# A change to a kernel

A Trainium2 kernel in Tile. Each change is traced through the code before it is run; then its result is given, and at the end why.

## The inputs

From the reference program:

~~~python
D_MODEL = 1024
BATCH = 1
SEQ = 1024
DEPTH = 2
GRID_W = 64
CTX_LEN = 256
EPS = 1e-6
CONV_W = 3
SSD_HEADS = 8
SSD_HEAD_DIM = 64
SSD_GROUPS = 2
SSD_STATE = 64
SSD_CHUNK = 128
SSD_HPG = SSD_HEADS // SSD_GROUPS
SSD_INNER = SSD_HEADS * SSD_HEAD_DIM
SSD_CONV_DIM = SSD_INNER + 2 * SSD_GROUPS * SSD_STATE
NA_HEADS = 4
NA_HEAD_DIM = 64
NA_INNER = NA_HEADS * NA_HEAD_DIM
NA_ROWS = 8
NA_COLS = 16
NA_QBLOCK = 16
NA_KBLOCK = NA_QBLOCK + NA_COLS
HG_HEADS = 4
HG_KDIM = 64
HG_VDIM = 64
HG_K = HG_HEADS * HG_KDIM
HG_V = HG_HEADS * HG_VDIM
HG_CHUNK = 64
D_MIX = SSD_INNER + NA_INNER + HG_V
D_FF = 2816
IN_WIDTHS = (SSD_INNER, SSD_CONV_DIM, 2 * SSD_HEADS, 3 * NA_INNER, HG_K, 2 * HG_K, HG_V, HG_V)
D_IN = sum(IN_WIDTHS)
kernel_name = 'hybrid_ssd_natten_hgrn2_dit'
_first_inputs = setup_inputs
_narrow_inputs = setup_inputs
~~~

The reference program's inputs, by name, type and shape:

~~~text
x: float32 [1, 1024, 1024]
c: float32 [1, 1024]
ctx: float32 [1, 256, 1024]
c_ctx: float32 [1024]
ada_w: float32 [2, 1024, 6144]
ada_b: float32 [2, 6144]
norm_mix_pre: float32 [2, 1024]
norm_mix_post: float32 [2, 1024]
norm_ffn_pre: float32 [2, 1024]
norm_ffn_post: float32 [2, 1024]
w_in: float32 [2, 1024, 3344]
ssd_conv_w: float32 [2, 3, 768]
ssd_conv_b: float32 [2, 768]
ssd_dt_bias: float32 [2, 2, 8]
ssd_a_log: float32 [2, 2, 8]
ssd_d: float32 [2, 8]
ssd_norm: float32 [2, 512]
na_rpb: float32 [2, 4, 15, 31]
hg_lb_logits: float32 [2, 256]
hg_norm: float32 [2, 64]
w_out: float32 [2, 1024, 1024]
ffn_w_up: float32 [2, 1024, 5632]
ffn_conv_w: float32 [2, 3, 2816]
ffn_conv_b: float32 [2, 2816]
ffn_w_down: float32 [2, 2816, 1024]
~~~

## The kernel

This version passes the check below. Parts that the changes do not touch are left out, as marked.

~~~python
from contextlib import ExitStack
import numpy as np
import concourse.bass as bass
import concourse.tile as tile
from concourse import mybir
F32 = mybir.dt.float32
F32R = mybir.dt.float32r
BF16 = mybir.dt.bfloat16
I32 = mybir.dt.int32
U8T = mybir.dt.uint8
AF = mybir.ActivationFunctionType
ALU = mybir.AluOpType
DM = 1024
# ... lines 14 to 17 left out
KT = DM // 128
# ... lines 19 to 105 left out
ADA_RUN = 2
class Kern:
# ... lines 108 to 113 left out
        self.sb = es.enter_context(tc.tile_pool(name="sb", bufs=1))
        self.ps = es.enter_context(tc.tile_pool(name="ps", bufs=1, space=P))
        self.dr = es.enter_context(tc.tile_pool(name="dr", bufs=1, space=bass.MemoryType.DRAM))
    BUFS = {"U": 10, "F": 10, "D": 3, "wr": 4, "w": 4, "S": 8, "E": 3, "O": 1}
    PB = {"g": 2, "m": 6}
    def t(self, tag, shape, dt=F32, name="t"):
        self.n += 1
        return self.sb.tile(list(shape), dt, tag=tag, name=f"{tag}_{name}{self.n}", bufs=self.BUFS[tag])
# ... lines 122 to 197 left out
            ("scb", 6, A["ssd_conv_b"][l].rearrange("(a b) -> a b", b=128)),
            ("sn", 4, A["ssd_norm"][l].rearrange("(a b) -> a b", b=128)),
        ):
            self.dma(r[o:o + k, :], src)
            names[nm] = o
            o += k
        hn = A["hg_norm"][l]
        for i in range(2):
            self.dma(r[o:o + 1, 64 * i:64 * i + 64], hn.unsqueeze(0))
        names["hgn"] = o
        o += 1
        pp = self.p("m")
        self.tr(pp[:, 0:o], r[0:o, :])
        ca = self.c([128, 45], name="colA", bufs=2)
        self.vcopy(ca, pp[:, 0:o])
        r2 = self.t("S", [128, 128], name="rowsB")
        self.dma(r2[0:66, :], A["ffn_conv_w"][l].rearrange("k (a b) -> (k a) b", b=128))
        self.dma(r2[66:88, :], A["ffn_conv_b"][l].rearrange("(a b) -> a b", b=128))
        pp = self.p("m")
        self.tr(pp[:, 0:88], r2[0:88, :])
        cb = self.c([128, 88], name="colB", bufs=2)
        self.vcopy(cb, pp[:, 0:88])
        C = {k: ca[:, v:v + {"nmp": 8, "nfp": 8, "scw": 18, "scb": 6, "sn": 4, "hgn": 1}[k]]
             for k, v in names.items()}
        half = self.c([128, 24], name="scwh", bufs=2)
        self.ts(half, ca[:, names["scw"]:names["scw"] + 24], 0.5)
        C["scwh"], C["scbh"] = half[:, 0:18], half[:, 18:24]
        half = self.c([128, 5], name="snh", bufs=2)
        self.ts(half, ca[:, names["sn"]:names["sn"] + 5], 0.5)
        C["snh"], C["hgnh"] = half[:, 0:4], half[:, 4:5]
        C["fcw"], C["fcb"] = cb[:, 0:66], cb[:, 66:88]
        dtb = self.c([128, 16], name="dtb", bufs=2)
        self.dma(dtb, self.bcast_rows(A["ssd_dt_bias"][l].rearrange("a b -> (a b)"), 16))
        an = self.c([128, 16], name="an", bufs=2)
        self.dma(an, self.bcast_rows(A["ssd_a_log"][l].rearrange("a b -> (a b)"), 16))
        self.act(an, an, AF.Exp)
        self.ts(an, an, -1.0)
        C["dtb"], C["an"] = dtb, an
        db = self.t("S", [128, 8], name="sdb")
        self.dma(db, self.bcast_rows(A["ssd_d"][l], 8))
        sd = self.c([128, 4], name="sdc", bufs=2)
        for i in range(2):
            self.vcopy(sd[64 * i:64 * i + 64, :],
                       db[64 * i:64 * i + 64, :].rearrange("p (a b) -> p a b", b=2)[:, :, i])
        C["sd"] = sd
        return C
    def lower_bounds(self):
        r = self.t("S", [4, 128], name="rowsL")
        self.dma(r, self.A["hg_lb_logits"].rearrange("l (a b) -> (l a) b", b=128))
        pp = self.p("m")
        self.tr(pp[:, 0:4], r)
        x = self.c([128, 4], name="lbx")
        self.vcopy(x, pp[:, 0:4])
        m = self.c([128, 2], name="lbm")
        self.tt(m, x[:, 0:2], x[:, 2:4], ALU.max)
        self.tt(x[:, 0:2], x[:, 0:2], m, ALU.subtract)
        self.tt(x[:, 2:4], x[:, 2:4], m, ALU.subtract)
        self.act(x, x, AF.Exp)
        self.tt(m, x[:, 0:2], x[:, 2:4], ALU.add)
        self.nc.vector.reciprocal(m, m)
        self.tt(x[:, 0:2], x[:, 0:2], m, ALU.mult)
        self.tt(x[:, 2:4], x[:, 2:4], m, ALU.mult)
        self.lb = self.c([128, 2, 2], name="lb")
        self.tt(self.lb[:, 0, :], x[:, 0:2], x[:, 0:2], ALU.subtract)
        self.tt(m, x[:, 0:2], x[:, 2:4], ALU.add)
        self.tt(self.lb[:, 1, :], m, x[:, 0:2], ALU.subtract)
        self.olb = self.c([128, 2, 2], name="olb")
        self.ts(self.olb, self.lb, -1.0, 1.0, ALU.mult, ALU.add)
        self.holb = self.c([128, 2, 2], name="holb")
        self.ts(self.holb, self.olb, 0.5)
    def cond(self):
        r = self.t("S", [16, 128], name="rowsC")
        self.dma(r[0:8, :], self.A["c"].rearrange("o (a b) -> (o a) b", b=128))
        self.dma(r[8:16, :], self.A["c_ctx"].rearrange("(a b) -> a b", b=128))
        pp = self.p("m")
        self.tr(pp[:, 0:16], r)
        x = self.t("E", [128, 16], name="cx")
        self.vcopy(x, pp[:, 0:16])
        s = self.t("E", [128, 16], name="csg")
        self.act(s, x, AF.Sigmoid)
# ... lines 278 to 299 stand in the diff
        def go():
            pp = self.adaP[l, i]
            k = self.adaN.get((l, i), 0)
            self.adaN[l, i] = k + 1
            for a in range(4):
                self.mm(pp[32 * a:32 * a + 2, cs], self.scol[:, kt, :], w[:, a, :], start=(k % KT == 0),
                        stop=(k % KT == KT - 1))
            if k == 4 * KT - 1:
                self.ada_store(l, i)
        self.ada_pend.append(go)
    def first_mod(self):
        A = self.A
        sc = self.t("E", [128, KT, 32], name="scol")
        self.nc.gpsimd.memset(sc, 0.0)
        self.vcopy(sc[:, :, 0:2], self.scol)
        r = self.t("S", [24, 128], name="rowsM")
        pp = self.p("m")
        for kt in range(KT):
            w = self.t("U", [128, 4, 512], name="aw")
            self.dma(w, A["ada_w"][0][128 * kt:128 * kt + 128, 0:2048].rearrange("p (a b) -> p a b", b=512))
            for q in range(4):
                self.mm(pp[32 * q:32 * q + 32, :], sc[:, kt, :], w[:, q, :], start=(kt == 0), stop=(kt == KT - 1))
            if kt == 0:
                self.dma(r[0:16, :], A["ada_b"][0][0:2048].rearrange("(a b) -> a b", b=128))
                self.dma(r[16:24, :], A["norm_mix_pre"][0].rearrange("(a b) -> a b", b=128))
                pr = self.p("m")
                self.tr(pr[:, 0:24], r)
                bw = self.t("E", [128, 24], name="bw")
                self.vcopy(bw, pr[:, 0:24])
        v = self.t("S", [128, 512], name="am")
        self.vcopy(v, pp)
        pt = self.p("m")
        for k in range(4):
            self.tr(pt[:, 128 * k:128 * k + 128], v[:, 128 * k:128 * k + 128])
        x = self.c([128, 2, 2, 8], name="modc", bufs=3)
        for who in range(2):
            for s in range(2):
                a = pt.rearrange("p (k s q w) -> p w s q k", k=4, s=2, q=2)[:, who, s]
                f = lambda a: a.rearrange("p (q k) -> p q k", q=2)
                self.tt(f(x[:, who, s, :]), a, f(bw[:, 8 * s:8 * s + 8]), ALU.add)
            self.stt(x[:, who, 1, :], x[:, who, 1, :], 1.0, bw[:, 16:24], ALU.add, ALU.mult)
        return x
    def ada_store(self, l, i):
        pp = self.adaP.pop((l, i))
        b = self.t("E", [128, 512], name="ab")
        for q in range(4):
            c0 = 2048 * i + 512 * q
            src = self.A["ada_b"][l][c0:c0 + 512]
            self.dma(b[32 * q:32 * q + 2, :],
                     bass.AP(tensor=src.tensor, offset=src.offset, ap=[[0, 2]] + [list(x) for x in src.ap]))
        for q in range(4):
            qs = slice(32 * q, 32 * q + 2)
            self.tt(b[qs], b[qs], pp[qs], ALU.add)
            c0 = 2048 * i + 512 * q
            self.dma(self.adaD[l][:, c0:c0 + 512], b[32 * q:32 * q + 2, :])
    def mod_cols(self, l, sec, w):
        r = self.t("S", [32, 128], name="rowsM")
        self.dma(r, bass.AP(tensor=self.adaD[l][:, :].tensor, offset=self.adaD[l][:, sec * DM:].offset,
                            ap=[[6 * DM, 2], [128, 16], [1, 128]]))
        pp = self.p("m")
        self.tr(pp[:, 0:32], r)
        x = self.c([128, 2, 2, 8], name="modc", bufs=3)
        self.vcopy(x.rearrange("p a b c -> p (a b c)"), pp[:, 0:32])
        for a in range(2):
            self.ts(x[:, a, 1, :], x[:, a, 1, :], 1.0, op0=ALU.add)
            self.tt(x[:, a, 1, :], x[:, a, 1, :], w, ALU.mult)
        return x
    def gate_rows(self, l, sec, wpost, need_ctx, tag):
        gates = {0: self.t("F", [128, DM], name="gate")}
        if tag == "U":
            w = self.t("U", [128, 4, 512], name="wpost")
            if need_ctx:
                gates[1] = w[:, 2:4, :].rearrange("p a b -> p (a b)")
            w = [w[:, q, :] for q in range(2)]
        else:
            w = [self.t(tag, [128, 512], name="wpost") for q in range(2)]
            if need_ctx:
                gates[1] = self.t("F", [128, DM], name="gate")
        for q in range(2):
            self.dma(w[q], self.bcast_rows(wpost[512 * q:512 * q + 512], 512))
        for who in sorted(gates, reverse=True):
            g = gates[who]
            self.dma(g, self.bcast_rows(self.adaD[l][who, sec * DM:(sec + 1) * DM], DM))
# ... lines 383 to 417 left out
    def xn_to_u(self, b, xns, mod, u=None, o0=0, keep=None):
# ... lines 419 to 421 left out
        for ft in range(KT):
# ... lines 423 to 454 left out
    def post(self, acc, blocks, h_in, h_out, gates, mod, hold, keep=None):
# ... lines 456 to 460 left out
        def fetch():
            if not todo:
                return
            tts = todo.pop(0)
# ... lines 465 to 506 left out
        def second(p):
# ... lines 508 to 511 left out
            self.xn_to_u(b, halves.pop(p), mod, U[b], 128 * tt - BLK[b][0], keep)
# ... lines 513 to 515 left out
    def load_w(self, src, rows, cols, split_eng="a", tag="w"):
# ... lines 517 to 520 left out
        for r0 in range(0, rows, step):
            raw = self.t("wr", [128, step, cols], name="wr")
# ... lines 523 to 525 left out
    def gemm(self, out, W, u, b, c0=0, c1=128, o=0, n=None):
# ... lines 527 to 530 left out
        for w, hl in seq:
            for kt in range(KT):
                self.mm(out, w[:, kt, c0:c1], u[b][hl][kt][:, ts_], start=(k == 0), stop=(k == 3 * KT - 1))
                k += 1
        self.ada_tick()
    def gemm_cols(self, l, u, col, blocks, evict, w="w_in"):
        W = self.load_w(self.A[w][l][:, col:col + 128], KT, 128)
# ... lines 538 to 542 left out
    def gemm_pair(self, l, u, cols, blocks, evicts):
        W = [self.load_w(self.A["w_in"][l][:, c:c + 128], KT, 128) for c in cols]
# ... lines 545 to 550 left out
    def load_wt(self, l, pieces, tags):
        cw = sum(w for _, w in pieces)
        Ws = []
        for g in range(2):
            H = self.t(tags[g], [128, 4, cw], F32R, name="wtH")
            L = self.t(tags[g], [128, 4, cw], F32R, name="wtL")
            for k in range(4):
                raw = self.t("wr", [128, cw], name="wrt")
# ... lines 559 to 566 left out
    def gemm_tok(self, u, tt, W, evict):
# ... lines 568 to 572 left out
        for wi, hl in ((0, "H"), (0, "L"), (1, "H")):
            for kt in range(KT):
                self.mm(pp, u[b][hl][kt][:, o:o + 128], Ws[kt // 4][wi][:, kt % 4, :], start=(n == 0), stop=(n == 23))
                n += 1
        evict(tt, pp)
    def hg_in(self, l, u, pr):
# ... lines 579 to 582 left out
        for d in range(2):
            def ev(b, pp, d=d):
                t0, n = BLK[b]
                s = self.t("E", [128, 512], name="sg")[:, 0:n]
# ... lines 587 to 593 left out
        def evq(b, pp):
            t0, n = BLK[b]
            s = self.t("E", [128, 512], name="sg")[:, 0:n]
# ... lines 597 to 600 left out
    def hg_body(self, l, pr, ins, clo):
# ... lines 602 to 704 left out
        for g in groups:
# ... lines 706 to 708 left out
            with self.tc.high_priority():
                for st in range(3):
                    for ci, c in enumerate(g):
                        tsl = slice(128 * c, 128 * c + 128)
                        first, last = (st, ci) == (0, 0), (st, ci) == (2, len(g) - 1)
                        for h in range(2):
                            hp = slice(64 * h, 64 * h + 64)
                            o = ph[h][hp, 128 * ci:128 * ci + 128]
                            if st == 0:
                                self.mm(o, V[:, c, 64 * h:64 * h + 64], Wm[:, h, c, :], start=first, stop=last)
                            else:
                                self.mm(o, St[hp, c, st - 1, :], ZQ[hp, 2 - st, tsl], start=first, stop=last)
# ... lines 721 to 757 left out
    def silu_ev(self, dst):
        def ev(b, pp):
            t0, n = BLK[b]
            s = self.t("E", [128, 512], name="sg")[:, 0:n]
# ... lines 762 to 878 left out
        tiles = [0, 1] + ([2 + x for x in range(max(0, j - 1), min(7, j + 1) + 1)] if j >= 0 else [])
# ... lines 880 to 889 left out
    def na_body(self, pr, qk, need_ctx):
# ... lines 891 to 896 left out
        for n in range(len(units) + lag + 2):
# ... lines 898 to 904 left out
            if 0 <= k < len(units):
                j = units[k][0]
                PT[k] = self.na_transpose(P.pop(k), 2 if j < 0 else min(7, j + 1) - max(0, j - 1) + 3)
            k = n - lag - 1
            if 0 <= k < len(units) and k % 2:
                with self.tc.high_priority():
                    self.na_out(pr, V, units[k][0], [PT.pop(k - 1), PT.pop(k)], out)
# ... lines 912 to 1037 left out
    def ssd_x(self, l, u, C, B, dtp):
        Bt, Us = self.t("F", [128, NT, 128], name="Bt"), {}
        todo = self.ssd_b_steps(B, Bt)
        def some(n):
            for _ in range(min(n, len(todo))):
                todo.pop(0)()
# ... lines 1044 to 1066 left out
    def ssd_x_steps(self, l, j, x, Bt, Us, dtp):
# ... lines 1068 to 1085 left out
        def sums(gi):
            g = groups[gi]
            k = len(g)
            s = tok.pop(gi).rearrange("p (a h k) -> p a h k", h=2, k=64)
            pu = self.p("m")
            xw = []
            for d in range(2):
                xw.append(self.t("E", [128, 512], name="xw")[:, 0:128 * k])
# ... lines 1094 to 1148 left out
    def ssd_weights(self, Cm, c, g, u, r, cs):
# ... lines 1150 to 1152 left out
        for d in range(2):
# ... lines 1154 to 1156 left out
            e = self.t("S", [128, 4, 128], name="E")
# ... lines 1158 to 1192 left out
    def ssd_body(self, B, Cm, rows, cols, C, clo, ms, done):
# ... lines 1194 to 1203 left out
        for n, (c, g) in enumerate(units):
# ... lines 1205 to 1208 left out
            with self.tc.high_priority():
                self.ssd_outputs(g, L[c][0], W.pop(n), Y[c])
            if g == 1:
                self.ssd_gate(C, c, L[c][1], Y.pop(c))
            elif c - 1 in L:
                self.ssd_squares(c - 1, L.pop(c - 1)[1], ms)
                done(c - 1)
        yield 3.0
        self.ssd_squares(NT - 1, L.pop(NT - 1)[1], ms)
        done(NT - 1)
    def mix_half(self, half, C, b, ms):
# ... lines 1220 to 1225 left out
        for k in range(4):
# ... lines 1227 to 1234 left out
            if j >= 6:
                y = self.t("wr", [128, n], name="gate")
# ... lines 1237 to 1250 left out
    def load_wo(self, l, half, nh, tag):
# ... lines 1252 to 1254 left out
        for k0 in (0, 2):
            h, lo = (self.t(tag, [128, 2, 512], F32R, name="wo") for _ in range(2))
            for k in range(2):
                raw = self.t("wr", [128, 512], name="wr")
# ... lines 1259 to 1263 left out
    def out_tile(self, M, W, tt, b):
# ... lines 1265 to 1267 left out
        for wi, hl in ((0, 0), (0, 1), (1, 0)):
            for kt in range(4):
                self.mm(pp, M[b][hl][:, kt, o:o + 128], W[wi][kt], start=(k == 0), stop=(k == 11))
                k += 1
        return pp
    def out_first(self, l, C, blocks):
        M = {}
        for nh in range(2):
# ... lines 1276 to 1278 left out
            for b in blocks:
                for tt in range(BLK[b][0] // 128, sum(BLK[b]) // 128):
                    x = self.t("E", [128, 512], name="o1")
# ... lines 1282 to 1284 left out
    def out_second(self, l, M, R, blocks, acc):
        Ws = [self.load_wo(l, 0, nh, "wF"[nh]) for nh in range(2)]
        for b in blocks:
            t0 = BLK[b][0] // 128
            for tt in range(t0, sum(BLK[b]) // 128):
                for nh in range(2):
                    x = self.t("E", [128, 512], name="o2")
# ... lines 1292 to 1323 left out
    def ffn_first(self, l, v, blocks, C):
# ... lines 1325 to 1327 left out
        Wg = self.load_w(up[:, 0:128], KT, 128)
        Wu = self.load_w(up[:, DFF:DFF + 128], KT, 128)
        at = lo = 0 if 0 in blocks else BLK[1][0]
# ... lines 1331 to 1404 left out
    def ffn_seven(self, l, v, op, blocks, C, j, late):
# ... lines 1406 to 1408 left out
        def load(tag, kh, col):
            r = self.t(tag, [128, 4, 128], name="wr")
# ... lines 1411 to 1427 left out
        b11, b21 = load("wr", 0, 128 * j), load("wr", 1, 128 * j)
        b12, b22 = load("E", 0, DFF + 128 * j), load("E", 1, DFF + 128 * j)
        w11 = wsplit(b11)
        t3, t1 = self.t("wr", [128, 4, 128], name="t3"), self.t("E", [128, 4, 128], name="t1")
# ... lines 1432 to 1447 left out
            elif i == 1:
                ctx(pg[0], w["P2"], 1, False, True)
                self.acopy(raw[:, 1:257], pg[0])
            else:
                pg[1] = self.p("g")[:, 0:256]
                if "P3" not in w:
                    w["P3"] = wsplit(b22)
                ctx(pg[1], w["P3"], 1, True, False)
                ctx(pg[1], wsplit(b12), 0, False, True)
        o1, o2 = self.roff(1), self.roff(2)
        product("P1", None, "A11")
        self.acopy(p1, pp["P1"])
        context(0)
        padd(t1, b12, b11, ALU.subtract)
        t2 = b11
        padd(t2, t3, b11)
        t4 = b21
        if late:
            w["P2"] = wsplit(b21)
            padd(t4, b21, t2, ALU.subtract)
            product("P2", None, "A12")
            self.tt(raw[:, o1:o1 + 512], p1, pp["P2"], ALU.add)
            context(1)
            product("P4", t4, "A22")
            context(2)
            product("P6", t2, "S2")
            self.tt(u2, p1, pp["P6"], ALU.add)
        else:
            w["P6"] = wsplit(t2)
            w["P2"] = wsplit(b21)
            padd(t4, b21, t2, ALU.subtract)
            product("P6", None, "S2")
            self.tt(u2, p1, pp["P6"], ALU.add)
            product("P2", None, "A12")
            self.tt(raw[:, o1:o1 + 512], p1, pp["P2"], ALU.add)
            context(1)
        yield 8.0
        product("P7", t3, "S3")
        self.tt(u3, u2, pp["P7"], ALU.add)
        if late:
            self.tt(raw[:, o2:o2 + 512], u3, pp["P4"], ALU.add)
            self.ffn_conv(C, j, raw, t, [(1, FW - 2)])
        product("P5", t1, "S1")
        self.acopy(c12, pp["P5"])
        padd(c22, u3, c12)
        padd(c12, u2, c12)
        if not late:
            product("P4", t4, "A22")
            self.tt(raw[:, o2:o2 + 512], u3, pp["P4"], ALU.add)
            self.ffn_conv(C, j, raw, t, [(1, FW - 2)])
        product("P3", b22, "S4")
        self.tt(c12, c12, pp["P3"], ALU.add)
        if has_ctx:
            if not late:
                context(2)
            x = self.t("S", [128, 512], name="hx")[:, 0:256]
            self.tt(x, t[:, 1:257], pg[1], ALU.mult)
            self.hid_store(j, x, 0, 256)
        for b, x in ((1, c12), (2, c22)):
            o = self.roff(b)
            self.tt(x, t[:, o:o + 512], x, ALU.mult)
            self.hid_store(j, x, BLK[b][0], 512)
        yield 11.0
    def load_wd(self, l, j, tag):
        if tag == "U":
            tl = self.t("U", [128, 2, 1024], F32R, name="dw")
            H, L = tl[:, 0], tl[:, 1]
        else:
            H, L = (self.t(tag, [128, 1024], F32R, name="dw") for _ in range(2))
        for q in range(2):
            c = slice(512 * q, 512 * q + 512)
            raw = self.t("wr", [128, 512], name="wrd")
            self.dma(raw, self.A["ffn_w_down"][l][128 * j:128 * j + 128, c])
            self.split(H[:, c], L[:, c], raw, "a")
        return H, L
    def ffn(self, l, v, blocks, C):
        plain = self.ffn_plain(l, v, blocks, C, 1)
        next(plain)
        op, rest = self.ffn_sums(v, len(blocks) == 3)
        drain(plain)
# ... lines 1528 to 1533 stand in the diff
        jobs = {p: [(j, "U" if p < last else "Fw"[i % 2]) for i, j in enumerate(grp)] for p, grp in enumerate(PASSES)}
        W = {p: [] for p in jobs}
        def more(p):
            if p in jobs and jobs[p]:
                W[p].append(self.load_wd(l, *jobs[p].pop(0)))
        while jobs[0]:
            more(0)
        for p, grp in enumerate(PASSES):
            if p == last:
                yield 0.0
            n = len(grp)
            def values(tt):
                L = self.t("S", [128, 5, 128], F32R, name="hL")[:, 0:n, :]
                H = self.t("S", [128, 5, 128], F32R, name="hH")[:, 0:n, :]
                x = L.bitcast(F32)
                self.dma(x, self.hidD[p][tt])
                self.split(H, L, x, "a")
                return H, L
            nxt = values(tiles[0])
            for i, tt in enumerate(tiles):
                H, L = nxt
                if i + 1 < len(tiles):
                    nxt = values(tiles[i + 1])
                for q in range(2):
                    pp = self.p("m")
                    c = slice(512 * q, 512 * q + 512)
                    k = 0
                    for jj, (wH, wL) in enumerate(W[p]):
                        for a, w in ((H, wH), (L, wH), (H, wL)):
                            self.mm(pp, a[:, jj, :], w[:, c], start=(k == 0), stop=(k == 3 * n - 1))
                            k += 1
                    a = self.half(acc(tt), q)
                    if p == 0:
# ... lines 1567 to 1576 stand in the diff
                    yield 1.4 * n
            while p + 1 in jobs and jobs[p + 1]:
# ... lines 1579 to 1585 stand in the diff
        Wi = self.load_wt(0, *HEAD[0])
        mod = self.first_mod()
        Wh = Wi, self.load_wt(0, *HEAD[1])
        X.append(self.first_norm(1))
        U = {0: self.xn_to_u(0, X[0], mod)}
        X.append(self.first_norm(2))
        for b in (1, 2):
            U[b] = self.xn_to_u(b, X[b], mod)
        C = {0: self.layer_cols(0)}
        self.lower_bounds()
        h1 = [self.dram([T, DM], f"h1_{l}") for l in range(2)]
        h2 = self.dram([T, DM], "h2")
        self.mixD = self.dram([8, 128, T], "mixD")
        self.zD = self.dram([4, 128, T], "zD")
        self.xD = self.dram([4, 128, T], "xD")
        self.accD = self.dram([T, DM], "accD")
        self.uD = self.dram([KT, 128, T], "uD")
        self.hidD = [self.dram([NT, 128, len(grp), 128], f"hid{p}") for p, grp in enumerate(PASSES)]
        self.gD = self.dram([2, 128, T], "gD")
        self.iD = self.dram([T, 256], "iD")
        self.xtD = self.dram([T, 512], "xtD")
        self.vD = self.dram([T, 256], "vD")
        self.cvD = self.dram([2, 32, T], "cvD")
        self.hsD = self.dram([NT, 128, 512], "hsD")
        self.ada_todo = [(0, i, kt, q) for i in (1, 2) for q in range(4) for kt in range(KT)]
        for l in range(2):
            clo = 0 if l == 0 else 2
            lat = [0, 1, 2] if l == 0 else [1, 2]
            U = self.layer(l, U, C, clo, lat, h1, h2, Wh)
    def head_weights(self, l):
        return [self.load_wt(l, *x) for x in HEAD]
    def head(self, l, U, dtr, W):
        def evi(tt, pp):
            x = self.t("E", [128, 256], name="ix")
            self.acopy(x, pp[:, 0:256])
            self.vcopy(dtr[:, tt, :], pp[:, 256:272])
            self.dma(self.iD[128 * tt:128 * tt + 128, :], x)
        def evv(tt, pp):
            x = self.t("E", [128, 256], name="vx")
            self.acopy(x, pp)
            self.dma(self.vD[128 * tt:128 * tt + 128, :], x)
        Wi, Wv = W or self.head_weights(l)
        for tt in range(NT):
            self.gemm_tok(U, tt, Wi, evi)
            self.gemm_tok(U, tt, Wv, evv)
            yield 5.3
    def layer(self, l, U, C, clo, lat, h1, h2, Wh):
        A = self.A
        need_ctx = l == 0
        dtr = self.t("O", [128, NT, 16], name="dtr") if l == 0 else self.dtr
        if l == 0:
            drain(self.head(l, U, dtr, Wh))
        self.na_tables(l)
        z = lambda j: self.silu_cols(l, U, lat, O_Z + 128 * j, self.zD[j])
        g = lambda j: self.silu_cols(l, U, lat, O_G + 128 * j, self.gD[j])
        ms = self.c([128, 16], name="ssdms")
        hg = drain(self.hg_in(l, U, 0))
        dtp = self.dt_proc(dtr, C[l])
        qk = weave(self.hg_body(l, 0, hg, clo), chain(z(0), z(1), z(2), self.na_qk(l, U, 0, need_ctx)), 1.0)[-1]
        hg = weave(self.na_body(0, qk, need_ctx), chain(self.hg_in(l, U, 1)), 1.0)[-1]
        qk = weave(self.hg_body(l, 1, hg, clo), chain(z(3), g(0), self.na_qk(l, U, 1, need_ctx)), 1.0)[-1]
        B, Cm = weave(self.na_body(1, qk, need_ctx), chain(self.ssd_bc(l, U, C[l])), 1.0)[-1]
        drain(self.ssd_x(l, U, C[l], B, dtp))
        rows, cols = self.ssd_factors()
        M, R = {}, {}
        def done(c):
            for b in lat:
                if c == sum(BLK[b]) // 128 - 1:
                    M[b], R[b] = self.mix_half(0, C[l], b, ms)
        weave(self.ssd_body(B, Cm, rows, cols, C[l], clo, ms, done), chain(g(1), self.out_first(l, C[l], lat)), 1.0)
        self.ada_flush()
        gates = self.gate_rows(l, 2, A["norm_mix_post"][l], need_ctx, "S")
        mod = self.mod_cols(l, 3, C[l]["nfp"])
        acc = self.new_acc(lat)
        hin = (lambda tt: (A["ctx"][0][128 * tt:128 * tt + 128, :] if tt < 2
                           else A["x"][0][128 * (tt - 2):128 * (tt - 2) + 128, :])) if l == 0 else \
            (lambda tt: h2[128 * tt:128 * tt + 128, :])
        hm = lambda tt: h1[l][128 * tt:128 * tt + 128, :]
        v, first, second = self.post(acc, lat, hin, hm, gates, mod, 0, self.uD)
# ... lines 1665 to 1671 stand in the diff
        self.ada_flush()
        gates = self.gate_rows(l, 5, A["norm_ffn_post"][l], need_ctx, "U")
        if l == 0:
            mod = self.mod_cols(1, 0, C[1]["nmp"])
            U, first, second = self.post(acc2, lat, hm, lambda tt: h2[128 * tt:128 * tt + 128, :], gates, mod, 5)
            self.dtr = self.t("O", [128, NT, 16], name="dtr")
            overlap(ffn, 2, first, second, self.head(1, U, self.dtr, None))
            return U
        _, first, _ = self.post(acc2, lat, hm, lambda tt: self.out[0][128 * (tt - 2):128 * (tt - 2) + 128, :], gates, None, 8)
        overlap(ffn, 1, first, [], None)
    def tap(self, name, ap):
        if name in self.dbg:
            self.dma(self.dbg[name], ap[:, 0:T] if len(ap.shape) == 2 else ap)
_INS = ['x', 'c', 'ctx', 'c_ctx', 'ada_w', 'ada_b', 'norm_mix_pre', 'norm_mix_post', 'norm_ffn_pre', 'norm_ffn_post',
        'w_in', 'ssd_conv_w', 'ssd_conv_b', 'ssd_dt_bias', 'ssd_a_log', 'ssd_d', 'ssd_norm', 'na_rpb', 'hg_lb_logits',
        'hg_norm', 'w_out', 'ffn_w_up', 'ffn_conv_w', 'ffn_conv_b', 'ffn_w_down']
def kernel(**inputs):
    import concourse.bacc as bacc
    from concourse.bass_utils import run_bass_kernel_spmd
    nc = bacc.Bacc("TRN2", target_bir_lowering=False, num_devices=1, dynamic_dma_scratch_size=1024)
    arrays, A = {}, {}
    for name in _INS:
        a = np.ascontiguousarray(inputs[name])
        arrays[f"in_{name}"] = a
        A[name] = nc.dram_tensor(f"in_{name}", a.shape, mybir.dt.from_np(a.dtype), kind="ExternalInput").ap()
    for name, a in host_consts().items():
        arrays[f"k_{name}"] = a
        A[name] = nc.dram_tensor(f"k_{name}", a.shape, mybir.dt.from_np(a.dtype), kind="ExternalInput").ap()
    out = nc.dram_tensor("out_0", (1, LAT, DM), F32, kind="ExternalOutput").ap()
    with tile.TileContext(nc, schedule_with_timeline_sim=True) as tc:
        with ExitStack() as es:
            Kern(es, tc, A, out).run()
    r = run_bass_kernel_spmd(nc, [arrays], core_ids=[0])
    return r.results[0]["out_0"]
~~~

## The check

Each version is built for the chip and then run in the instruction-level simulator with its race detector on. The run must end, and the outputs must be finite and agree with the reference within bounds. A version can fail by a data race, a semaphore race, a deadlock, NaN or inf, wrong values, a read of memory that it has not written, or a refusal by the build. The simulator fills memory that was never written with NaN and refuses most reads of bytes that still belong to an earlier tile. Tile gives a tile its slot at its first write; tiles of one tag take their slots in the order in which the code first writes them, while other ready work may be reordered; a deadlock over slots is found when the kernel is built.

## Change 1, to the kernel above

~~~diff
--- before.py
+++ after.py
@@ -278,22 +278,22 @@
         self.scol = self.c([128, KT, 2], name="scol")
         self.tt(self.scol[:, :, 0], x[:, 0:8], s[:, 0:8], ALU.mult)
         self.tt(self.scol[:, :, 1], x[:, 8:16], s[:, 8:16], ALU.mult)
-    def ada_tick(self):
-        if len(self.ada_pend) >= ADA_RUN or not self.ada_todo:
+    def ada_tick(self, run=ADA_RUN, tags=("wr",)):
+        if len(self.ada_pend) >= run or not self.ada_todo:
             with self.tc.high_priority():
                 while self.ada_pend:
                     self.ada_pend.pop()()
         if self.ada_todo:
-            self.ada_tile(*self.ada_todo.pop(0))
+            self.ada_tile(*self.ada_todo.pop(0), tags[len(self.ada_todo) % len(tags)])
     def ada_flush(self):
         while self.ada_todo or self.ada_pend:
             self.ada_tick()
-    def ada_tile(self, l, i, kt, q):
+    def ada_tile(self, l, i, kt, q, tag):
         if l not in self.adaD:
             self.adaD[l] = self.dram([2, 6 * DM], f"ada{l}")
         if (l, i) not in self.adaP:
             self.adaP[l, i] = self.p("m")
-        w = self.t("wr", [128, 4, 128], name="aw")
+        w = self.t(tag, [128, 4, 128], name="aw")
         cs = slice(128 * q, 128 * q + 128)
         src = self.A["ada_w"][l][128 * kt:128 * kt + 128, 2048 * i:2048 * i + 2048]
         self.dma(w, src.rearrange("p (a b) -> p a b", b=512)[:, :, cs])
@@ -1528,6 +1528,7 @@
         rest()
         for j in range(2, NFF):
             drain(self.ffn_seven(l, v, op, blocks, C, j, j == 2))
+        self.ada_todo, self.ada_next = self.ada_next, []
         self.facc = acc = self.new_acc(blocks)
         tiles = range(BLK[blocks[0]][0] // 128, NT)
         last = len(PASSES) - 1
@@ -1567,10 +1568,10 @@
                         self.acopy(a, pp)
                     else:
                         self.tt(a, a, pp, ALU.add)
-                    if p < last:
-                        self.ada_tick()
-                if p == 1:
-                    self.ada_tick()
+                    if p < last and (p, i) >= (0, 2):
+                        self.ada_tick(4, ("E", "wr", "E", "wr", "E"))
+                if p in (1, 2):
+                    self.ada_tick(4, ("E", "wr", "E", "wr", "E"))
                 if i % 2 == 0:
                     more(p + 1)
                 if p == last:
@@ -1579,7 +1580,7 @@
                 more(p + 1)
     def run(self):
         A = self.A
-        self.adaD, self.adaP, self.adaN, self.ada_pend, self.ada_todo = {}, {}, {}, [], []
+        self.adaD, self.adaP, self.adaN, self.ada_pend, self.ada_todo, self.ada_next = {}, {}, {}, [], [], []
         self.consts()
         self.cond()
         X = [self.first_norm(0)]
@@ -1665,7 +1666,7 @@
         overlap(self.out_second(l, M, R, lat, acc), 2, first, second, self.ffn_first(l, v, lat, C[l]))
         if l == 0:
             C[1] = self.layer_cols(1)
-            self.ada_todo = [(1, i, kt, q) for i in range(3) for q in range(4) for kt in range(KT)]
+            self.ada_next = [(1, i, kt, q) for i in range(3) for q in range(4) for kt in range(KT)]
         ffn = self.ffn(l, v, lat, C[l])
         next(ffn)
         acc2 = self.facc
~~~

### Trace

1. The diff, hunk by hunk.
 - `ada_tick` gains `run` and `tags`. The flush threshold becomes `run`, and each tile's tag is `tags[len(self.ada_todo) % len(tags)]`.
 - `ada_tile` gains `tag`. The tile `w` of [128, 4, 128] fp32 may now sit in "E" (3 slots) as well as "wr" (4 slots).
 - `ffn` swaps `ada_next` into `ada_todo` after the `ffn_seven` loop.
 - The pass loop's ticks start at `(p, i) >= (0, 2)`. The extra tick per tile runs in passes 1 and 2. All of them use run 4 and five tags.
 - `run` initialises `ada_next`.
 - `layer` fills `ada_next` instead of `ada_todo`.

2. Are the call forms sound? In `self.ada_tile(*self.ada_todo.pop(0), tags[...])` the starred argument is evaluated first, so the length is taken after the pop: 95 down to 0. The popped tuple has four entries and `tag` is the fifth. With the default `tags=("wr",)` the index is always 0. `ADA_RUN` is a module constant defined before the class. Other printed callers (`gemm`, `ada_flush`) pass nothing and keep run 2 with "wr". These forms hold.

3. Who writes `ada_next` before `ffn` reads it? `run` sets it to [] first. Layer 0 sets 96 entries (3 × 4 × 8) before `ffn = self.ffn(...)`, and the generator body starts only at `next(ffn)`. In layer 1 nothing refills it, so the swap gives []. Does the swap overwrite unfinished work? In layer 0 the first 64 entries are drained by `self.ada_flush()` before `gate_rows(l, 2, ...)`, so `ada_todo` and `ada_pend` are both empty at the swap. In layer 1 they are empty as well.

4. Accumulation order is the delicate point. `self.ada_pend.pop()()` runs the newest first, and `go` takes `start=(k % KT == 0)` from the execution count, while `cs` comes from the tile's own `q`. If a batch straddled a multiple of 8, one column group's matmuls would run under another group's start. The skill page on PSUM says a `first_mm` clears the bits of the whole bank in the written quadrants, so such a mix would give wrong sums silently. Are batches aligned?
 With run 4: ticks 1 to 4 append tiles 0 to 3. Tick 5 runs 3, 2, 1, 0 with k = 0..3 and appends tile 4. Tick 9 runs 7, 6, 5, 4 with k = 4..7, where `stop` falls on k = 7. Tiles 8 to 11 then start with k = 8 and `start` true on tile 11, which is also q = 1. Every batch is [4b, 4b+3], inside one group of 8. The order of kt inside a sum is immaterial.

5. Can run 2 and run 4 mix on these 96 tiles? `gemm` ticks with run 2, but between the swap and the first yield `ffn` runs alone, and its printed body calls no `gemm`. `ada_flush` uses run 2 and would misalign only if it began with 3 pending and work left over.
 The ticks are counted for l = 0: blocks start at token 0, and NT is 10 (1280 tokens / 128). `PASSES` is left out; its groups hold at most 5 (the tile [128, 5, 128]), and NFF is 2816/128 = 22, so there are at least 5 passes and `last` is at least 4. Pass 0 gives 8 tiles × 2 = 16, pass 1 gives 10 × 3 = 30, pass 2 gives 30, pass 3 gives 20. The sum is 96, exactly the list. After tick 96 `ada_todo` is empty and 4 tiles pend; the flush, or a later tick if there are more passes, takes the `not self.ada_todo` branch and runs all four. No mixed batch arises.

6. Does the holding of tiles outrun the slots? The tag sequence, from lengths 95, 94, 93, 92, 91, is E, E, wr, E, wr, repeating. Batches of 4:
 - tiles 0–3: E E wr E
 - tiles 4–7: wr E E wr
 - tiles 8–11: E wr E E
 - tiles 12–15: wr E wr E
 - tiles 16–19: E wr E wr
 The next batch repeats the first. The most held without a reader issued is 3 of E and 2 of wr. A tick flushes before it loads, so tile 8's E write follows the matmuls of tiles 5 and 6 in the code. E has exactly 3 slots, so a fourth pending E tile in one batch, whose matmuls come first because the newest is popped first, would be the deadlock.

7. Which other E write can fall there? `ada_store` takes `ab` in "E". It is called when k equals 31, the last closure popped of a batch (tiles 28–31, executed 31 down to 28). All four tiles' matmuls are issued ahead of that write, so its slot comes free from matmuls that do not depend on `ab`. The pass loop itself takes "S" for `values`, "wr" for `wrd`, "U", "F" or "w" for `dw`, and "m" PSUM; the E tiles of `ffn_seven` have all their readers issued before the swap. `new_acc`, `half` and `split` are left out, and no printed line puts an E tile in them.

8. The "wr" side: `more(p + 1)` takes two `wrd` tiles, each read by its `split` right away. With at most 2 of 4 slots held by pending tiles, two remain for `wrd`, which recycle without any ada matmul. In the kernel before the change two "wr" tiles could also be pending. This count does not grow.

9. PSUM: `adaP[l, i]` takes one "m" bank at its first matmul. Tick 33 runs the batch that stores and pops (1, 0), and only afterwards creates (1, 1). One bank of six is held at a time, as earlier; `pp` keeps five.

10. Data in E: `w` is 4 × 128 × 4 = 2048 bytes per partition, equal to the [128, 512] fp32 E tiles already used, so E does not grow. The DMA writes all 2048 bytes, and `w[:, a, :]` reads only those. The dtype stays F32, so the matmul operands are unchanged.

11. Late consumers: `mod_cols(1, 0, ...)` reads `adaD[1]` after the flush that stores i = 2. `gate_rows(0, 5, ...)` reads `adaD[0]`, which was complete earlier. Layer 1's sections were all stored in layer 0. The order of writer and reader is kept.

12. Weighing: no fault followed from a printed line. The riskiest new access is the third pending E tile in a batch such as tiles 0–3, with every E slot held. It is closed by the flush at `len(self.ada_pend) >= run` coming before the next load, and by `ada_store` running last in its batch. The second risk, a straddled accumulation group, is closed by 4 dividing 8 and by the tick count of 96. What remains is a hidden E user inside the pass loop. The forecast is a pass.

Verdict before the run: it passes the check (chance of passing: 87 in 100).

### Result

The version passed the check. It also gave the right result on a Trainium2 chip.

## Why change 1 passed

A near version deadlocked:

~~~text
DeadlockException: Deadlock detected!
Tile wr_t31678_10425 (needed by I-10427, InstTensorTensor from kernel.py::1432) is waiting for a slot of tag 'wr' of pool 'sb' (bufs=4); all of that tag's slots are held by wr_aw1658_10346, wr_aw1661_10376, wr_wr1673_10414, wr_wr1674_10416.
Tile E_wr1705_10627 (needed by I-10628, InstDMACopy from kernel.py::133) is waiting for a slot of tag 'E' of pool 'sb' (bufs=3); all of that tag's slots are held by E_t11679_10426, E_wr1675_10418, E_wr1676_10420.
If the tiles on a line above must be live at the same time, raise bufs= for their tag or give some of them another tag.
[cut]
~~~

From that version to this one:

~~~diff
--- before.py
+++ after.py
@@ -1529,4 +1529,5 @@
         for j in range(2, NFF):
             drain(self.ffn_seven(l, v, op, blocks, C, j, j == 2))
+        self.ada_todo, self.ada_next = self.ada_next, []
         self.facc = acc = self.new_acc(blocks)
         tiles = range(BLK[blocks[0]][0] // 128, NT)
@@ -1570,5 +1571,5 @@
                     if p < last and (p, i) >= (0, 2):
                         self.ada_tick(4, ("E", "wr", "E", "wr", "E"))
-                if p in (1, 2) and i < 7:
+                if p in (1, 2):
                     self.ada_tick(4, ("E", "wr", "E", "wr", "E"))
                 if i % 2 == 0:
@@ -1580,5 +1581,5 @@
     def run(self):
         A = self.A
-        self.adaD, self.adaP, self.adaN, self.ada_pend, self.ada_todo = {}, {}, {}, [], []
+        self.adaD, self.adaP, self.adaN, self.ada_pend, self.ada_todo, self.ada_next = {}, {}, {}, [], [], []
         self.consts()
         self.cond()
@@ -1666,5 +1667,5 @@
         if l == 0:
             C[1] = self.layer_cols(1)
-            self.ada_todo = [(1, i, kt, q) for i in range(3) for q in range(4) for kt in range(KT)]
+            self.ada_next = [(1, i, kt, q) for i in range(3) for q in range(4) for kt in range(KT)]
         ffn = self.ffn(l, v, lat, C[l])
         next(ffn)
~~~

The easiest break was an `aw` tile still pending while `ffn_seven` runs. The near version filled `self.ada_todo` before `next(ffn)`, so the default ticks in `gemm` could load "wr" tiles during `ffn_plain`. The message shows two left over: `wr_aw1658_10346` and `wr_aw1661_10376`. With `wr_wr1673_10414` and `wr_wr1674_10416` (likely `b11`, `b21`), all four slots are full and `t3`, `wr_t31678_10425`, waits.

A pending tile alone is not fatal, because ready matmuls may be reordered ahead. The kernel before the change flushed at two pending tiles, before any further load, so nothing later was needed. With run 4 the first flush also needs two later tiles, loaded only in the pass loop; by the five tags at least one of them is an E tile. `self.ada_pend.pop()()` runs the newest first, into the same PSUM tile, so the matmuls of the two `aw` tiles likely queue behind matmuls whose tiles come after `ffn_seven`'s in tag order. Those wait on `t3`: a cycle. The message's E line shows that queue stalled too.

`self.ada_todo, self.ada_next = self.ada_next, []` after the `ffn_seven` loop, with the list parked in `ada_next`, prevents it: no ada tile is loaded until the loop's "wr" and E tiles are written. The rule, first writes in tag order and a slot held until its readers, comes from Tile and the message.

The trace in hindsight. The forecast was right. Steps 3 and 5 decided it: both lists are empty at the swap, and no `gemm` runs between the swap and the first yield. Step 3 used its fact to show that the swap overwrites no unfinished work, and step 5 used its fact for accumulation alignment; that the empty lists also keep "wr" slots free for `b11`, `b21` and `t3`, the danger the near run met, was not stated. Step 6 found the related slot rule inside a batch.

Recounted: 16 + 30 + 30 + 20 = 96; batches hold at most 3 E and 2 wr; 4 divides 8. Step 5 rested on the unprinted `PASSES`, step 7 on the unprinted `new_acc`, `half` and `split`. The pass settles the doubt about a hidden E user in the pass loop.

To carry over. When a change lets loaded tiles wait for a larger batch whose newest member is consumed first into one accumulator, check that no code writing the same tags and holding their slots lies between the first load and the flush.
